# Deferred softmax normalisation in the differential-attention half: the map combine and the drain of its output bank

A Trainium2 kernel in raw Bass, reviewed for correctness before it was run.

## The reference

~~~python
import math
import jax, jax.numpy as jnp
from jax import lax
import numpy as np
D_MODEL = 1024
BATCH = 1
SEQ = 512
DEPTH = 1
CHUNK = 64
Q_BLOCK = 128
FOX_HEADS = 8
FOX_HEAD_DIM = 64
FOX_WIDTH = FOX_HEADS * FOX_HEAD_DIM
DIFF_HEADS = 4
DIFF_HALF_DIM = 64
DIFF_HEAD_DIM = 2 * DIFF_HALF_DIM
DIFF_WIDTH = DIFF_HEADS * DIFF_HEAD_DIM
MIX_WIDTH = FOX_WIDTH + DIFF_WIDTH
IN_COLS = 3 * FOX_WIDTH + FOX_HEADS + 3 * DIFF_WIDTH
PEER_HEADS = 8
PEER_N_KEYS = 128
PEER_N_EXPERTS = PEER_N_KEYS * PEER_N_KEYS
PEER_HALF_DIM = 128
PEER_QUERY_DIM = 2 * PEER_HALF_DIM
PEER_TOPK = 16
PEER_TOKEN_BLOCK = 128
RMS_EPS = 1e-6
kernel_name = "hybrid_fox_diffattn_peer_block"
def _rmsnorm(x, g):
    xf = x.astype(jnp.float32)
    y = xf * lax.rsqrt(jnp.mean(xf * xf, axis=-1, keepdims=True) + RMS_EPS)
    return (y * g.astype(jnp.float32)).astype(x.dtype)
def _alibi_slopes(n):
    return jnp.asarray([2.0 ** (-8.0 * (i + 1) / n) for i in range(n)], dtype=jnp.float32)
def _sweep(body, n_blocks):
    out = lax.map(body, jnp.arange(n_blocks))
    nb, b, h, qb, dv = out.shape
    return out.transpose(1, 0, 3, 2, 4).reshape(b, nb * qb, h * dv)
def _forgetting_attention(q, k, v, log_f):
    seq = q.shape[2]
    scale = FOX_HEAD_DIM ** -0.5
    c = jnp.cumsum(log_f, axis=-1)
    key_pos = jnp.arange(seq)
    def body(i):
        start = i * Q_BLOCK
        qb = lax.dynamic_slice_in_dim(q, start, Q_BLOCK, axis=2)
        cq = lax.dynamic_slice_in_dim(c, start, Q_BLOCK, axis=2)
        t = start + jnp.arange(Q_BLOCK)
        logits = (jnp.einsum('bhqd,bhkd->bhqk', qb, k).astype(jnp.float32) * scale
                  + (cq[..., :, None] - c[..., None, :]))
        mask = key_pos[None, :] <= t[:, None]
        p = jax.nn.softmax(jnp.where(mask, logits, -jnp.inf), axis=-1)
        return jnp.einsum('bhqk,bhkd->bhqd', p.astype(v.dtype), v)
    return _sweep(body, seq // Q_BLOCK)
def _differential_attention(q1, k1, q2, k2, v, lam, lambda_init, subln_g):
    seq = q1.shape[2]
    scale = DIFF_HALF_DIM ** -0.5
    slopes = _alibi_slopes(DIFF_HEADS)
    key_pos = jnp.arange(seq)
    def body(i):
        start = i * Q_BLOCK
        q1b = lax.dynamic_slice_in_dim(q1, start, Q_BLOCK, axis=2)
        q2b = lax.dynamic_slice_in_dim(q2, start, Q_BLOCK, axis=2)
        t = start + jnp.arange(Q_BLOCK)
        dist = jnp.abs(t[:, None] - key_pos[None, :]).astype(jnp.float32)
        alibi = -slopes[:, None, None] * dist[None]
        mask = (key_pos[None, :] // CHUNK) <= (t[:, None] // CHUNK)
        l1 = jnp.einsum('bhqd,bhkd->bhqk', q1b, k1).astype(jnp.float32) * scale + alibi
        l2 = jnp.einsum('bhqd,bhkd->bhqk', q2b, k2).astype(jnp.float32) * scale + alibi
        a1 = jax.nn.softmax(jnp.where(mask, l1, -jnp.inf), axis=-1)
        a2 = jax.nn.softmax(jnp.where(mask, l2, -jnp.inf), axis=-1)
        attn = a1 - lam * a2
        o = jnp.einsum('bhqk,bhkd->bhqd', attn.astype(v.dtype), v)
        return _rmsnorm(o, subln_g) * (1.0 - lambda_init)
    return _sweep(body, seq // Q_BLOCK)
def _peer(xn, w_q, sub_keys, u_tab, v_tab):
    b, s, d = xn.shape
    blocks = xn.reshape(-1, PEER_TOKEN_BLOCK, d)
    def body(xb):
        q = (xb @ w_q).reshape(PEER_TOKEN_BLOCK, PEER_HEADS, 2, PEER_HALF_DIM)
        sc = jnp.einsum('thpd,hpkd->thpk', q, sub_keys).astype(jnp.float32)
        s1, i1 = lax.top_k(sc[:, :, 0], PEER_TOPK)
        s2, i2 = lax.top_k(sc[:, :, 1], PEER_TOPK)
        cand = (s1[..., :, None] + s2[..., None, :]).reshape(PEER_TOKEN_BLOCK, PEER_HEADS, -1)
        cidx = (i1[..., :, None] * PEER_N_KEYS + i2[..., None, :]).reshape(PEER_TOKEN_BLOCK, PEER_HEADS, -1)
        top_s, pos = lax.top_k(cand, PEER_TOPK)
        eidx = jnp.take_along_axis(cidx, pos, axis=-1)
        g = jax.nn.softmax(top_s, axis=-1).astype(xb.dtype)
        u_sel = jnp.take(u_tab, eidx, axis=0)
        hid = jax.nn.gelu(jnp.einsum('thkd,td->thk', u_sel, xb), approximate=False) * g
        v_sel = jnp.take(v_tab, eidx, axis=0)
        return jnp.einsum('thk,thkd->td', hid, v_sel)
    return lax.map(body, blocks).reshape(b, s, d)
def setup_inputs(seed: int = 0) -> dict:
    key = jax.random.key(seed)
    ks = jax.random.split(key, 17)
    f32 = jnp.float32
    n = lambda k, shape, sc: jax.random.normal(k, shape, f32) * sc
    return {
        "x": n(ks[0], (BATCH, SEQ, D_MODEL), 1.0),
        "norm1_g": 1.0 + n(ks[1], (DEPTH, D_MODEL), 0.02),
        "w_in": n(ks[2], (DEPTH, D_MODEL, IN_COLS), D_MODEL ** -0.5),
        "b_f": 2.5 + n(ks[3], (DEPTH, FOX_HEADS), 0.5),
        "lambda_q1": n(ks[4], (DEPTH, DIFF_HALF_DIM), 0.1),
        "lambda_k1": n(ks[5], (DEPTH, DIFF_HALF_DIM), 0.1),
        "lambda_q2": n(ks[6], (DEPTH, DIFF_HALF_DIM), 0.1),
        "lambda_k2": n(ks[7], (DEPTH, DIFF_HALF_DIM), 0.1),
        "subln_g": 1.0 + n(ks[8], (DEPTH, DIFF_HEAD_DIM), 0.02),
        "w_out": n(ks[9], (DEPTH, MIX_WIDTH, D_MODEL), MIX_WIDTH ** -0.5),
        "norm2_g": 1.0 + n(ks[10], (DEPTH, D_MODEL), 0.02),
        "peer_w_q": n(ks[11], (DEPTH, D_MODEL, PEER_HEADS * PEER_QUERY_DIM), D_MODEL ** -0.5),
        "peer_sub_keys": n(ks[12], (DEPTH, PEER_HEADS, 2, PEER_N_KEYS, PEER_HALF_DIM), PEER_HALF_DIM ** -0.5),
        "peer_u": n(ks[13], (DEPTH, PEER_N_EXPERTS, D_MODEL), D_MODEL ** -0.5),
        "peer_v": n(ks[14], (DEPTH, PEER_N_EXPERTS, D_MODEL), 0.5),
        "final_g": 1.0 + n(ks[15], (D_MODEL,), 0.02),
    }
def reference(x, norm1_g, w_in, b_f, lambda_q1, lambda_k1, lambda_q2, lambda_k2,
              subln_g, w_out, norm2_g, peer_w_q, peer_sub_keys, peer_u, peer_v, final_g):
    b, s, _ = x.shape
    split_pts = np.cumsum([FOX_WIDTH, FOX_WIDTH, FOX_WIDTH, FOX_HEADS, DIFF_WIDTH, DIFF_WIDTH])
    h = x
    for layer in range(DEPTH):
        xn = _rmsnorm(h, norm1_g[layer])
        proj = xn @ w_in[layer]
        qa, ka, va, fa, qb, kb, vb = jnp.split(proj, split_pts, axis=-1)
        heads_a = lambda t: t.reshape(b, s, FOX_HEADS, FOX_HEAD_DIM).transpose(0, 2, 1, 3)
        log_f = jax.nn.log_sigmoid((fa + b_f[layer]).astype(jnp.float32)).transpose(0, 2, 1)
        out_a = _forgetting_attention(heads_a(qa), heads_a(ka), heads_a(va), log_f)
        heads_b = lambda t: t.reshape(b, s, DIFF_HEADS, DIFF_HEAD_DIM).transpose(0, 2, 1, 3)
        qb_h, kb_h, vb_h = heads_b(qb), heads_b(kb), heads_b(vb)
        lambda_init = 0.8 - 0.6 * math.exp(-0.3 * layer)
        lam = (jnp.exp(jnp.sum(lambda_q1[layer].astype(jnp.float32) * lambda_k1[layer].astype(jnp.float32)))
               - jnp.exp(jnp.sum(lambda_q2[layer].astype(jnp.float32) * lambda_k2[layer].astype(jnp.float32)))
               + lambda_init)
        out_b = _differential_attention(
            qb_h[..., :DIFF_HALF_DIM], kb_h[..., :DIFF_HALF_DIM],
            qb_h[..., DIFF_HALF_DIM:], kb_h[..., DIFF_HALF_DIM:],
            vb_h, lam, lambda_init, subln_g[layer])
        mixed = jnp.concatenate([out_a, out_b], axis=-1)
        h = h + mixed @ w_out[layer]
        hn = _rmsnorm(h, norm2_g[layer])
        h = h + _peer(hn, peer_w_q[layer], peer_sub_keys[layer], peer_u[layer], peer_v[layer])
    return _rmsnorm(h, final_g)
_drawn_inputs = setup_inputs
def setup_inputs(seed=0):
    import zlib
    import numpy as np
    out = dict(_drawn_inputs(seed))
    spreads = {}
    factors = {}
    for name, (base, spread) in spreads.items():
        noise = np.random.default_rng([zlib.crc32(name.encode()), seed]).standard_normal(out[name].shape)
        drawn = base * np.exp(spread * noise) if base else spread * noise
        out[name] = __import__('jax').numpy.asarray(drawn.astype(out[name].dtype))
    for name, factor in factors.items():
        out[name] = (out[name] * factor).astype(out[name].dtype)
    return out
~~~

## The kernel before

This version passed the check below.

Parts that the change does not touch are left out, as marked.

~~~python
import math
from contextlib import ExitStack
import concourse.bass as bass
from concourse import mybir
F32 = mybir.dt.float32
I32 = mybir.dt.int32
U32 = mybir.dt.uint32
ALU = mybir.AluOpType
ACT = mybir.ActivationFunctionType
AX = mybir.AxisListType.X
P = 128
HALF_BANK = 256
BANK = 512
EPS = 1e-6
BIG = 1e30
HUGE = 3e38
LAMBDA_INIT = 0.8 - 0.6 * math.exp(-0.3 * 0)
GROUPS = [[0], [1, 2, 3]]
HOSTS = 1
SHARE_ATTEND = [1.5, 2.2, 3.3, 4.4]
SHARE_ROWS = (3.6, 3.6)
SHARE_COLS = (1.0, 2.2)
EARLY_HEADS = 1
TURN_LAG, VALUES_LAG = 3, 4
COLS = 4
U_RING = 4
V_RING = 4
W_RING = 2
EARLY_PLACES = 6
EARLY_SLABS = 16
S_RING = 6
ROW_RING = 12
FOX = 512
# ... lines 34 to 43 left out
def build(nc, x, g1_cols, slabs, f_cols, b_f, lambda_q1, lambda_k1, lambda_q2, lambda_k2, subln_g,
          norm2_g, sub_cols, peer_u, peer_v, peer_uv, final_g, out):
    _, SEQ, D = x.shape
    KC = D // P
    FH = b_f.shape[1]
    HD = lambda_q1.shape[1]
    DH = subln_g.shape[1]
    NDH = D // 2 // DH
    FW = FH * HD
    TILES = SEQ // P
    K1 = P
    PH = sub_cols.shape[1] // (2 * P)
    TOPK = 16
    SLAB = HALF_BANK
    CHUNK = 64
    slopes = [2.0 ** (-8.0 * (i + 1) / NDH) for i in range(NDH)]
    HEADS = TILES * PH
    max_n = P * max(len(g) for g in GROUPS)
    in_kinds = []
    for kind, base in (("qa", 0), ("ka", FW), ("va", 2 * FW),
                       ("qb", 3 * FW + FH), ("kb", 4 * FW + FH), ("vb", 5 * FW + FH)):
        for c in range(0, FW, SLAB):
            in_kinds.append((kind, base + c, c))
    N_IN, N_OUT = len(in_kinds), (D // BANK) ** 2
    ITEMS = FH + NDH
    MAPS = FH + 2 * NDH
# ... lines 70 to 97 left out
    def share(p):
# ... lines 99 to 103 left out
        if kind in ("project", "query"):
# ... lines 105 to 107 left out
            return SHARE_ROWS[0] if by_rows else SHARE_COLS[0] + SHARE_COLS[1] * tiles
        return {"norm1": 4, "xT": 2, "forget": 6, "mix": 4, "mixT": 1, "turn": 1, "selq": 2, "norm2": 4, "hT": 2, "lambda": 1, "lamrow": 1, "keys": 1.0 * tiles}[kind]
    def woven(a, b):
        def placed(ps):
# ... lines 112 to 119 left out
    def pieces_of(g):
# ... lines 121 to 128 left out
        for t in tiles:
# ... lines 130 to 133 left out
            for s in range(steps_of(1)):
                dif += [("attend", t, 1, s)]
                if s == 2:
                    dif += [("mixT", g, t - 1, 1)] if t > tiles[0] else [("mixT", g, last, 0)]
            dif += [("mix", g, t)]
        ps += woven(fox, projections(g, N_IN // 2, N_IN))
        if g == 0:
# ... lines 141 to 161 left out
    GRP = TOPK // COLS
    SLOTS = HOSTS * PH * GRP
    GAPS = 2 * COLS + 1
# ... lines 165 to 167 left out
    AFTER = [[] for _ in range(SLOTS * GAPS)]
    total, at = sum(share(p) for p in later), 0.0
    for p in later:
        k = min(SLOTS * GAPS - 1, int(at / total * SLOTS * GAPS))
        searched = p[2] + p[1] * PH if p[0] == "keys" and (p[1] == 0 or p[2] == 0) else None
        assert searched is None or k < (searched - 1) * GRP * GAPS + 2 * COLS, p
        AFTER[k].append(p)
        at += share(p)
    ORDER = BEFORE + [p for ps in AFTER for p in ps]
    MM = []
    slab_order, slab_last_use = [], {}
    for p in ORDER:
        kind, slab_used = p[0], None
        if kind == "mixT":
            MM.append(("mixT", p[2], p[3]))
# ... lines 183 to 196 left out
        if kind == "query" and (len(GROUPS[p[1]]) > 1 or p[2] % 2 == 0):
            slab_used = (p[1], N_IN + N_OUT + p[2] // 2)
        if slab_used is not None:
            if slab_used not in slab_last_use:
                slab_order.append(slab_used)
            slab_last_use[slab_used] = len(MM) - 1
    mm_no = {name: i for i, name in enumerate(MM)}
    xs_no, xs_prev, reader = {}, {}, None
    for p in ORDER:
        if p[0] in ("norm1", "mix", "norm2"):
            kind, t = p[0], p[2]
            xs_no[(kind, t)] = len(xs_no) + 1
            xs_prev[(kind, t)] = reader
            if kind != "mix":
                reader = ("xT" if kind == "norm1" else "hT", t, 1)
    squares = {name: i + 1 for i, name in enumerate(n for n in xs_no if n[0] != "mix")}
    def mm_done(name):
        return mm_no[name] + 1
    ON_SCALAR = ("project", "turn", "mixT", "hT", "query", "keys")
    with ExitStack() as ctx:
        def sb(name, shape, dt=F32):
            return ctx.enter_context(nc.sbuf_tensor(name, shape, dt))
        def sem(name):
            return ctx.enter_context(nc.semaphore(name))
# ... lines 221 to 242 left out
        pT = map_mem[:, S_RING * SEQ:4 * D].rearrange("p (s n) -> p s n", s=2)
        mix = sb("mix", [P, D])
        staged = mix[:, FW:D].rearrange("p (a n) -> p a n", a=2)
        g2b = sb("g2b", [P, D])
        gfb = sb("gfb", [P, D])
# ... lines 248 to 263 left out
        lam_s = sb("lam_s", [1, 8])
        neglam = sb("neglam", [P, 1])
        stat = sb("stat", [P, 16])
        rstd2 = sb("rstd2", [P, TILES])
        negmax = sb("negmax", [P, MAPS])
        rowsum = sb("rowsum", [P, MAPS])
        rinv = sb("rinv", [P, MAPS])
        iota_i = sb("iota_i", [P, 16], I32)
        iota_f = sb("iota_f", [P, 16])
# ... lines 273 to 304 left out
        EARLY_ROWS, FREED_ROWS = 4, 8
        assert len(row_mem) == ROW_RING
        def bank(name):
            return ctx.enter_context(nc.psum_tensor(name, [P, BANK], F32))
# ... lines 309 to 311 left out
        tr_b = bank("tr")
        o_b = bank("o")
        x_in = [sem(f"x_in{t}") for t in range(TILES)]
        consts_in = sem("consts_in")
# ... lines 316 to 335 left out
        pv_done = sem("pv_done")
        o_drained = sem("o_drained")
        topk_step = sem("topk_step")
        gexp_done = sem("gexp_done")
# ... lines 340 to 368 left out
        HOSTED = HOSTS * PH * TOPK
# ... lines 370 to 378 left out
        TK = 28
        TK_IDX = 25
        TK_NEG = 26
        PARTS = 9
        FIN = 3
# ... lines 384 to 386 left out
        def _(sp):
# ... lines 388 to 402 left out
            for n in range(EARLY_PLACES - 1, N_IN):
                load_slab(n)
            sp.dma_start(g2b[:, :], norm2_g.broadcast_to([P, D])).then_inc(gains_in, 16)
            sp.dma_start(subkT[:, :, :].rearrange("p c n -> p (c n)"), sub_cols).then_inc(subk_in, 16)
            for n in range(N_IN, N_IN + N_OUT + 2):
                load_slab(n)
            for t in range(1, TILES):
                sp.dma_start(h[:, t, :], x[0, t * P:(t + 1) * P, :]).then_inc(x_in[t], 16)
            sp.dma_start(gfb[:, :], final_g.rearrange("(a n) -> a n", a=1).broadcast_to([P, D])).then_inc(out_done, 16)
            for n in range(N_IN + N_OUT + 2, len(slab_order)):
                load_slab(n)
# ... lines 414 to 418 left out
        def _(pool):
# ... lines 420 to 428 left out
            def gather_u(n, c):
                if n or c >= U_RING:
                    pool.wait_ge(dot_done, TOPK * n + c + 1 - U_RING)
                nc.gpsimd.indirect_dma_start(
                    out=u_ring[:, c % U_RING, :], out_offset=None, in_=peer_u[0],
                    in_offset=bass.IndirectOffsetOnAxis(ap=eidx[n % 3][:, c:c + 1], axis=0)).then_inc(u_in[c % U_RING], 16)
            def gather_v(n, c):
                if n or c >= V_RING:
                    pool.wait_ge(v_used, TOPK * n + c + 1 - V_RING)
                nc.gpsimd.indirect_dma_start(
                    out=v_ring[:, c % V_RING, :], out_offset=None, in_=peer_v[0],
                    in_offset=bass.IndirectOffsetOnAxis(ap=eidx[n % 3][:, c:c + 1], axis=0)).then_inc(v_in[c % V_RING], 16)
            def gather_row(n, c):
# ... lines 442 to 449 left out
                nc.gpsimd.indirect_dma_start(
                    out=row_mem[place], out_offset=None, in_=peer_uv,
                    in_offset=bass.IndirectOffsetOnAxis(ap=eidx[n % 3][:, c:c + 1], axis=0)).then_inc(row_in[place], 16)
            def numbers_of(n):
# ... lines 454 to 470 left out
        def _(pe):
# ... lines 472 to 502 left out
            def piece(kind, *p):
# ... lines 504 to 532 left out
                elif kind == "mixT":
                    g, t, hf = p
                    if hf == 0:
                        pe.wait_ge(o_drained, half_no[(t, 0)] + 1)
                    else:
                        pe.wait_ge(xs_ready, xs_no[("mix", t)])
                    transposes(("mixT", t, hf), lambda j: mix[:, (4 * hf + j) * P:(4 * hf + j + 1) * P])
                elif kind == "outproj":
                    g, sl, t = p
# ... lines 542 to 574 left out
            def attend(t, half, step):
# ... lines 576 to 600 left out
                if it in items:
# ... lines 602 to 604 left out
                    else:
                        pe.wait_ge(comb_done, NDH * t + it - FH + 1)
                    if k >= 1:
                        pe.wait_ge(tr_drained, k)
# ... lines 609 to 613 left out
                if it in items:
                    k = item_no[(t, it)]
                    pe.wait_ge(tr_drained, k + 1)
                    if it == items[0] and half_no[(t, half)] > 0:
                        pe.wait_ge(o_drained, half_no[(t, half)])
                    w = HD if it < FH else DH
                    col = HD * it if it < FH else DH * (it - FH)
                    vcol = col if it < FH else FW + col
                    for q in range(t + 1):
                        last = nc.tensor.matmul(o_b[:, col:col + w], pT[:, k % 2, q * P:(q + 1) * P], v_all[:, q, vcol:vcol + w],
                                                start=(q == 0), stop=(q == t))
                    last.then_inc(pv_done, 1)
# ... lines 626 to 649 left out
        def _(act):
# ... lines 651 to 655 left out
            def four(b):
                return b[:, :].rearrange("p (c n) -> p c n", c=4)
            def root(dst, src, scale, count=None):
                asked[0] += 1
                given[0] += 1
                act.wait_ge(norm_ask, asked[0])
                nc.scalar.activation(dst, src, ACT.Sqrt, scale=scale, bias=eps[:, 0:1]).then_inc(act_norm, 1)
            def norm_rows(kind, t, st):
                if xs_prev[(kind, t)] is not None:
                    act.wait_ge(mm_full, mm_done(xs_prev[(kind, t)]))
                if xs_no[(kind, t)] > 1:
# ... lines 667 to 674 left out
            def piece(kind, *p):
# ... lines 676 to 678 left out
                elif kind == "norm2":
                    act.wait_ge(*emptied(("outproj", p[0], N_OUT - 1, p[1])))
                    norm_rows(kind, p[1], 4)
                elif kind == "mix":
                    root(stat[:, 12:12 + NDH], stat[:, 8:8 + NDH], 1.0 / DH)
                elif kind == "project":
                    g, sl, q = p
# ... lines 686 to 690 left out
                    elif knd in ("va", "vb"):
                        col += FW if knd == "vb" else 0
                        nc.scalar.activation(v_all[:, GROUPS[g][q], col:col + SLAB], bk[:, 0:SLAB], ACT.Copy).then_inc(mm_copied, 1)
                    else:
# ... lines 695 to 756 left out
                elif kind == "attend":
# ... lines 758 to 761 left out
                    if it in items:
                        for m in maps_of(it):
# ... lines 764 to 766 left out
                            nc.scalar.activation(s, s, ACT.Exp, scale=-1.0, bias=negmax[:, m:m + 1],
                                                 accum_out=rowsum[:, m:m + 1]).then_inc(exp_done, 1)
                    it = items[0] + step - TURN_LAG
                    if it in items:
# ... lines 771 to 786 left out
                    nc.scalar.activation(diag[:, c, :], ident[:, :], ACT.Copy,
                                         scale=coef[:, par, g0 + c:g0 + c + 1]).then_inc(diag_done, 1)
            def fin_rt(t):
                act.wait_ge(fin_step, FIN * t + 1)
                nc.scalar.activation(stat[:, 7:8], stat[:, 6:7], ACT.Sqrt, scale=1.0 / D, bias=eps[:, 0:1]).then_inc(fin_root, 1)
            act.wait_ge(eps_ready, 1)
            act.wait_ge(pool_const, 6)
            for p_ in BEFORE:
                piece(*p_)
            gate_exp(0)
            for tile in range(HOSTS):
                for n in range(PH * tile, PH * tile + PH):
                    for grp in range(GRP):
                        for gap in range(GAPS):
                            if gap == 2 * COLS - 2:
                                gelu(n, n % 2, grp * COLS)
                            for p_ in pieces_in(n, grp, gap):
                                piece(*p_)
                        if tile and n == PH * tile and grp == 0:
                            fin_rt(tile - 1)
                        if grp == 2:
                            gate_exp(n + 1)
            for n in range(PH * HOSTS, HEADS):
                for grp in range(GRP):
                    peer_group(n, n % 2, grp * COLS)
                    if n % PH == 0 and grp == 0:
                        fin_rt(n // PH - 1)
                    if grp == 2 and n + 1 < HEADS:
                        gate_exp(n + 1)
            fin_rt(TILES - 1)
        @block.vector
        def _(dve):
            chain = [0]
            rooted = [0]
            handed = [0]
            def link(ins):
                chain[0] += 1
                ins.then_inc(dve_chain, 1)
                dve.wait_ge(dve_chain, chain[0])
            def from_act(ins, steps=1):
                ins.then_inc(norm_ask, 1)
                rooted[0] += steps
                dve.wait_ge(act_norm, rooted[0])
            def mm_wait(name):
                dve.wait_ge(mm_full, mm_done(name))
                return mm[mm_no[name] % len(mm)]
            def four(b):
                return b[:, :].rearrange("p (c n) -> p c n", c=4)
            def norm_root():
                rooted[0] += 1
                dve.wait_ge(act_norm, rooted[0])
            def piece(kind, *p):
                if kind == "norm1":
                    g, t = p
                    dve.wait_ge(x_in[t], 16)
                    norm_root()
                    link(nc.vector.reciprocal(stat[:, 2:3], stat[:, 1:2]))
                    nc.vector.tensor_scalar(xs[:, :], h[:, t, :], stat[:, 2:3], None, ALU.mult).then_inc(xs_ready, 1)
                elif kind == "xT":
                    g, t = p
                    j = GROUPS[g].index(t)
                    if j == 0 and g > 0:
                        dve.wait_ge(mm_full, mm_done(("query", g - 1, 2 * PH - 1)))
                    for hf in range(2):
                        bk = mm_wait(("xT", t, hf))
                        nc.vector.tensor_tensor(out=actT[:, 4 * hf:4 * hf + 4, j * P:(j + 1) * P], in0=four(bk),
                                                in1=g1c[:, 4 * hf:4 * hf + 4].unsqueeze(2).broadcast_to([P, 4, P]),
                                                op=ALU.mult).then_inc(mm_drained, 1)
                elif kind == "forget":
                    g, = p
                    n, t0 = P * len(GROUPS[g]), P * GROUPS[g][0]
                    dve.wait_ge(consts_in, 16 * 7)
                    bk = mm_wait(("forget", g))
                    nc.vector.tensor_scalar(z_f[:, 0:n], bk[0:FH, 0:n], bf[:, 0:1], None, ALU.add).then_inc(mm_drained, 1)
                    dve.wait_ge(*emptied(("forget", g)))
                    from_act(nc.vector.scalar_tensor_tensor(out=e_f[:, 0:n], in0=z_f[:, 0:n], scalar=-1.0, in1=z_f[:, 0:n],
                                                            op0=ALU.mult, op1=ALU.max), 2)
                    link(nc.vector.scalar_tensor_tensor(out=z_f[:, 0:n], in0=z_f[:, 0:n], scalar=0.0, in1=e_f[:, 0:n],
                                                        op0=ALU.min, op1=ALU.subtract))
                    init = 0.0 if t0 == 0 else c_all[:, t0 - 1:t0]
                    link(nc.vector.tensor_tensor_scan(c_all[:, t0:t0 + n], ones[0:FH, :].broadcast_to([FH, n]), z_f[:, 0:n],
                                                      init, ALU.mult, ALU.add))
                    for lo in (0, HD):
                        link(nc.vector.tensor_scalar(caug[lo:lo + FH, t0:t0 + n], c_all[:, t0:t0 + n], -1.0, None, ALU.mult))
                elif kind == "selq":
                    g, t = p
                    if t > 0:
                        dve.wait_ge(sc_full, map_no[(t - 1, FH - 1)] + 1)
                    for lo in (0, HD):
                        nc.vector.tensor_tensor(out=selq[lo + 32:lo + 32 + FH, :, :],
                                                in0=c_all[:, t * P:(t + 1) * P].unsqueeze(1).broadcast_to([FH, FH, P]),
                                                in1=ident[0:FH, 0:FH].unsqueeze(2).broadcast_to([FH, FH, P]),
                                                op=ALU.mult).then_inc(selq_ready, 1)
                elif kind == "lambda":
                    link(nc.vector.tensor_tensor(out=lam_in[:, 0:2, :], in0=lam_in[:, 0:2, :], in1=lam_in[:, 2:4, :], op=ALU.mult))
                    from_act(nc.vector.tensor_reduce(lam_s[0:1, 0:2], lam_in[:, 0:2, :], AX, ALU.add))
                    link(nc.vector.tensor_tensor(out=lam_s[0:1, 5:6], in0=lam_s[0:1, 3:4], in1=lam_s[0:1, 2:3], op=ALU.subtract))
                    link(nc.vector.tensor_scalar(sub_c[:, :], sub_c[:, :], 1.0 - LAMBDA_INIT, None, ALU.mult))
                    nc.vector.tensor_scalar(lam_s[0:1, 4:5], lam_s[0:1, 5:6], LAMBDA_INIT, None, ALU.subtract).then_inc(dve_const, 1)
                elif kind == "lamrow":
                    bk = mm_wait(("lamrow",))
                    nc.vector.tensor_copy(neglam[:, :], bk[:, 0:1]).then_inc(mm_drained, 1)
                    dve.wait_ge(*emptied(("lamrow",)))
                elif kind == "attend":
                    attend(*p)
                elif kind == "mix":
                    g, t = p
                    dve.wait_ge(pv_done, item_no[(t, ITEMS - 1)] + 1)
                    if t > 0:
                        dve.wait_ge(mm_full, mm_done(("mixT", t - 1, 1)))
                    nc.vector.tensor_copy(mix[:, FW:D], o_b[:, :]).then_inc(o_drained, 1)
                    dve.wait_ge(o_drained, half_no[(t, 1)] + 1)
                    if xs_prev[("mix", t)] is not None:
                        dve.wait_ge(mm_full, mm_done(xs_prev[("mix", t)]))
                    link(nc.vector.tensor_tensor(out=xs[:, 0:FW], in0=mix[:, FW:D], in1=mix[:, FW:D], op=ALU.mult))
                    from_act(nc.vector.tensor_reduce(stat[:, 8:8 + NDH], xs[:, 0:FW].rearrange("p (a n) -> p a n", a=NDH),
                                                     AX, ALU.add))
                    link(nc.vector.reciprocal(rinv[:, 0:NDH], stat[:, 12:12 + NDH]))
                    mb = mix[:, FW:D].rearrange("p (a n) -> p a n", a=NDH)
                    nc.vector.tensor_tensor(out=mb, in0=mb, in1=rinv[:, 0:NDH].unsqueeze(2).broadcast_to([P, NDH, DH]),
                                            op=ALU.mult).then_inc(xs_ready, 1)
                elif kind == "outproj":
                    g, sl, t = p
                    bk = mm_wait((kind, *p))
                    if sl >= N_OUT // 2:
                        dve.wait_ge(*emptied(("outproj", g, sl - N_OUT // 2, t)))
                    hs = h[:, t, sl % 2 * BANK:(sl % 2 + 1) * BANK]
                    nc.vector.tensor_tensor(out=hs, in0=bk[:, :], in1=hs, op=ALU.add).then_inc(mm_drained, 1)
                elif kind == "norm2":
                    g, t = p
                    dve.wait_ge(*emptied(("outproj", g, N_OUT - 1, t)))
                    norm_root()
                    if t == 0:
                        dve.wait_ge(gains_in, 16)
                    link(nc.vector.reciprocal(rstd2[:, t:t + 1], stat[:, 5:6]))
                    nc.vector.scalar_tensor_tensor(out=xs[:, :], in0=h[:, t, :], scalar=rstd2[:, t:t + 1], in1=g2b[:, :],
                                                   op0=ALU.mult, op1=ALU.mult).then_inc(xs_ready, 1)
            def attend(t, half, step):
                nk = P * (t + 1)
                items = items_of(half)
                it = items[0] + step
                if it in items:
                    for m in maps_of(it):
                        k = map_no[(t, m)]
                        dve.wait_ge(sc_full, k + 1)
                        if k >= S_RING:
                            t0, m0 = map_list[k - S_RING]
                            dve.wait_ge(tr_full, item_no[(t0, item_of(m0))] + 1)
                        strip, scale = (causal, -1.0) if m < FH else (dist, slopes[(m - FH) // 2])
                        nc.vector.tensor_tensor_reduce(out=s_maps[:, k % S_RING, 0:nk], in0=sc_b[k % len(sc_b)][:, 0:nk],
                                                       in1=strip[:, SEQ - nk:SEQ], scale=scale, scalar=HUGE,
                                                       op0=ALU.add, op1=ALU.min, accum_out=negmax[:, m:m + 1]).then_inc(sc_drained, 1)
                it = items[0] + step - 1
                if half == 1 and it in items:
                    m1, m2 = maps_of(it)
                    dve.wait_ge(exp_done, map_no[(t, m2)] + 1)
                    link(nc.vector.reciprocal(rinv[:, m1:m2 + 1], rowsum[:, m1:m2 + 1]))
                    link(nc.vector.tensor_scalar(rinv[:, m2:m2 + 1], rinv[:, m2:m2 + 1], neglam[:, 0:1], None, ALU.mult))
                    s1 = s_maps[:, map_no[(t, m1)] % S_RING, 0:nk]
                    s2 = s_maps[:, map_no[(t, m2)] % S_RING, 0:nk]
                    link(nc.vector.tensor_scalar(s2, s2, rinv[:, m2:m2 + 1], None, ALU.mult))
                    nc.vector.scalar_tensor_tensor(out=s1, in0=s1, scalar=rinv[:, m1:m1 + 1], in1=s2,
                                                   op0=ALU.mult, op1=ALU.add).then_inc(comb_done, 1)
                if half == 0 and step == steps_of(0) - 1:
                    dve.wait_ge(pv_done, item_no[(t, FH - 1)] + 1)
                    link(nc.vector.reciprocal(rinv[:, 0:FH], rowsum[:, 0:FH]))
                    if t > 0:
                        dve.wait_ge(mm_full, mm_done(("mixT", t - 1, 0)))
                    nc.vector.tensor_tensor(out=mix[:, 0:FW].rearrange("p (a n) -> p a n", a=FH),
                                            in0=o_b[:, :].rearrange("p (a n) -> p a n", a=FH),
                                            in1=rinv[:, 0:FH].unsqueeze(2).broadcast_to([P, FH, HD]),
                                            op=ALU.mult).then_inc(o_drained, 1)
            def after_topk(n, k):
                dve.wait_ge(topk_step, TK * n + k)
            def topk_first(n, par):
                dve.wait_ge(*emptied(("keys", n % PH, n // PH)))
                def after(k):
                    after_topk(n, k)
                s1 = [key_sc[:, n, 0:K1], key_sc[:, n, K1:2 * K1]]
                for q in range(2):
                    nc.vector.max(tk_v[:, q, 0:8], s1[q]).then_inc(topk_step, 1)
                for q in range(2):
                    after(q + 1)
                    nc.vector.match_replace(tk_w[:, q, :], tk_v[:, q, 0:8], s1[q], -HUGE).then_inc(topk_step, 1)
                for q in range(2):
                    nc.vector.max_index(tk_i[:, q, 0:8], tk_v[:, q, 0:8], s1[q]).then_inc(topk_step, 1)
                for q in range(2):
                    after(q + 3)
                    nc.vector.max(tk_v[:, q, 8:16], tk_w[:, q, :]).then_inc(topk_step, 1)
                for q in range(2):
                    after(q + 7)
                    nc.vector.max_index(tk_i[:, q, 8:16], tk_v[:, q, 8:16], tk_w[:, q, :]).then_inc(topk_step, 1)
                nc.vector.tensor_tensor(out=cand[:, :, :], in0=tk_v[:, 0, :].unsqueeze(2).broadcast_to([P, TOPK, TOPK]),
                                        in1=tk_v[:, 1, :].unsqueeze(1).broadcast_to([P, TOPK, TOPK]),
                                        op=ALU.add).then_inc(topk_step, 1)
                after(10)
                nc.vector.tensor_copy(tk_if[:, :, :], tk_i[:, :, :]).then_inc(topk_step, 1)
            def topk_second(n, par, part):
                def after(k):
                    after_topk(n, k)
                cf = cand[:, :, :].rearrange("p a b -> p (a b)")
                wf_ = cand_w[:, :, :].rearrange("p a b -> p (a b)")
                if part == 0:
                    after(11)
                    nc.vector.max(top_v[:, 0:8], cf).then_inc(topk_step, 1)
                elif part == 1:
                    after(13)
                    nc.vector.match_replace(wf_, top_v[:, 0:8], cf, -HUGE).then_inc(topk_step, 1)
                    nc.vector.max_index(top_p[:, 0:8], top_v[:, 0:8], cf).then_inc(topk_step, 1)
                elif part == 2:
                    after(14)
                    nc.vector.max(top_v[:, 8:16], wf_).then_inc(topk_step, 1)
                elif part == 3:
                    after(16)
                    nc.vector.max_index(top_p[:, 8:16], top_v[:, 8:16], wf_).then_inc(topk_step, 1)
                elif part == 4:
                    after(17)
                    nc.vector.tensor_scalar(top_hl[:, 0, :], top_p[:, :], 4, None, ALU.logical_shift_right).then_inc(topk_step, 1)
                    nc.vector.tensor_scalar(top_hl[:, 1, :], top_p[:, :], 15, None, ALU.bitwise_and).then_inc(topk_step, 1)
                elif part == 5:
                    after(19)
                    nc.vector.tensor_copy(top_hlf[:, :, :], top_hl[:, :, :]).then_inc(topk_step, 1)
                elif part == 6:
                    after(20)
                    nc.vector.tensor_tensor(out=onehot[:, :, :], in0=top_hlf[:, :, :].rearrange("p a b -> p (a b)").unsqueeze(2).broadcast_to([P, 2 * TOPK, TOPK]),
                                            in1=iota_f[:, :].unsqueeze(1).broadcast_to([P, 2 * TOPK, TOPK]),
                                            op=ALU.is_equal).then_inc(topk_step, 1)
                elif part == 7:
                    for q in range(2):
                        after(21)
                        oh = onehot[:, q * TOPK:(q + 1) * TOPK, :]
                        nc.vector.tensor_tensor(out=oh, in0=oh, in1=tk_if[:, q, :].unsqueeze(1).broadcast_to([P, TOPK, TOPK]),
                                                op=ALU.mult).then_inc(topk_step, 1)
                else:
                    after(23)
                    nc.vector.tensor_reduce(picked[:, :, :].rearrange("p a b -> p (a b)"), onehot[:, :, :], AX, ALU.add).then_inc(topk_step, 1)
                    after(24)
                    if n >= 3:
                        dve.wait_ge(v_used, TOPK * (n - 2))
                    nc.vector.scalar_tensor_tensor(out=eidx[n % 3][:, :], in0=picked[:, 0, :], scalar=float(K1), in1=picked[:, 1, :],
                                                   op0=ALU.mult, op1=ALU.add).then_inc(topk_step, 1)
                    nc.vector.tensor_scalar(gneg[:, :], top_v[:, 0:1], -1.0, None, ALU.mult).then_inc(topk_step, 1)
            def topk_gates(n, par):
                def after(k):
                    after_topk(n, k)
                dve.wait_ge(gexp_done, n + 1)
                nc.vector.reciprocal(gsum[:, :], gsum[:, :]).then_inc(topk_step, 1)
                after(27)
                nc.vector.tensor_scalar(gate[:, par, :], gexp[:, :], gsum[:, 0:1], None, ALU.mult).then_inc(topk_step, 1)
                after(28)
            def dot(n, par, c):
                dve.wait_ge(u_in[c % U_RING], 16 * (TOPK // U_RING) * n + 16 * (c // U_RING + 1))
                nc.vector.tensor_tensor_reduce(out=u_ring[:, c % U_RING, :], in0=u_ring[:, c % U_RING, :], in1=hn[:, :],
                                               scale=1.0, scalar=0.0, op0=ALU.mult, op1=ALU.add,
                                               accum_out=hid[:, par, c:c + 1]).then_inc(dot_done, 1)
            def row_dots(n, par, g0):
                for c in range(g0, g0 + COLS):
                    place, lap = row_place(n, c)
                    dve.wait_ge(row_in[place], 16 * lap)
                    nc.vector.tensor_tensor_reduce(out=u_row(n, c), in0=u_row(n, c), in1=hn[:, :],
                                                   scale=1.0, scalar=0.0, op0=ALU.mult, op1=ALU.add,
                                                   accum_out=hid[:, par, c:c + 1]).then_inc(dot_done, 1)
            def coefs(n, par, g0):
                dve.wait_ge(gelu_done, GRP * n + g0 // COLS + 1)
                nc.vector.tensor_tensor(out=coef[:, par, g0:g0 + COLS], in0=gel[:, par, g0:g0 + COLS],
                                        in1=gate[:, par, g0:g0 + COLS], op=ALU.mult).then_inc(coef_done, 1)
            def add_row(n, par, c):
                dve.wait_ge(v_in[c % V_RING], 16 * (TOPK // V_RING) * n + 16 * (c // V_RING + 1))
                dve.wait_ge(coef_done, GRP * n + c // COLS + 1)
                if n or c:
                    dve.wait_ge(v_used, TOPK * n + c)
                ht = h[:, n // PH, :]
                nc.vector.scalar_tensor_tensor(out=ht, in0=v_ring[:, c % V_RING, :], scalar=coef[:, par, c:c + 1], in1=ht,
                                               op0=ALU.mult, op1=ALU.add).then_inc(v_used, 1)
            def hn_tile(t):
                ht = h[:, t, :] if isinstance(t, int) else h[:, bass.ds(t, 1), :].rearrange("p a n -> p (a n)")
                rt = rstd2[:, t:t + 1] if isinstance(t, int) else rstd2[:, bass.ds(t, 1)]
                nc.vector.scalar_tensor_tensor(out=hn[:, :], in0=ht, scalar=rt, in1=g2b[:, :], op0=ALU.mult, op1=ALU.mult).then_inc(hn_ready, 1)
                dve.wait_ge(hn_ready, t + 1)
            def fin_tile(t):
# ... lines 1067 to 1075 left out
                nc.vector.tensor_tensor_reduce(out=xs[:, :], in0=fin[:, :], in1=fin[:, :], scale=1.0, scalar=0.0,
                                               op0=ALU.mult, op1=ALU.add, accum_out=stat[:, 6:7]).then_inc(fin_step, 1)
                dve.wait_ge(fin_root, t + 1)
                nc.vector.reciprocal(fin_inv[:, :], stat[:, 7:8]).then_inc(fin_step, 1)
                dve.wait_ge(fin_step, FIN * t + 2)
                nc.vector.scalar_tensor_tensor(out=fin[:, :], in0=fin[:, :], scalar=fin_inv[:, 0:1], in1=gfb[:, :],
                                               op0=ALU.mult, op1=ALU.mult).then_inc(fin_step, 1)
            nc.vector.memset(ones[:, :], 1.0)
            nc.vector.memset(ones_row[:, :], 1.0)
            nc.vector.memset(eps[:, :], EPS).then_inc(eps_ready, 1)
            nc.vector.memset(selq[:, :, :], 0.0)
            link(nc.vector.memset(caug[:, :], 0.0))
            dve.wait_ge(pool_const, 6)
            for lo in (0, HD):
                nc.vector.memset(caug[lo + 32:lo + 40, :], 1.0)
                nc.vector.tensor_copy(selq[lo:lo + FH, :, :], ident[0:FH, 0:FH].unsqueeze(2).broadcast_to([FH, FH, P]))
            nc.vector.tensor_copy(iota_f[:, :], iota_i[:, :])
            link(nc.vector.tensor_copy(dist[:, :], fin[:, 0:SEQ].bitcast(I32)))
            link(nc.vector.scalar_tensor_tensor(out=dist[:, :], in0=dist[:, :], scalar=-1.0, in1=dist[:, :], op0=ALU.mult, op1=ALU.max))
            link(nc.vector.tensor_scalar(dist[0:CHUNK, SEQ - CHUNK:SEQ], dist[0:CHUNK, SEQ - CHUNK:SEQ], BIG, None, ALU.add))
            dve.wait_ge(g1_in, 16)
            for p_ in BEFORE:
# ... lines 1098 to 1113 left out
            for tile in range(HOSTS):
# ... lines 1115 to 1142 left out
                for half in range(2):
                    link(nc.vector.memset(acc[half][:, :], 0.0))
            for n in range(PH * HOSTS, HEADS):
                t, par = n // PH, n % 2
# ... lines 1147 to 1164 left out
_TABLES = ('peer_u', 'peer_v')
_INS = ['x', 'g1_cols', 'slabs', 'f_cols', 'b_f', 'lambda_q1', 'lambda_k1', 'lambda_q2', 'lambda_k2', 'subln_g',
        'norm2_g', 'sub_cols', 'peer_u', 'peer_v', 'peer_uv', 'final_g']
def kernel(**inputs):
# ... lines 1169 to 1181 left out
    for name in _INS:
        a = _np.ascontiguousarray(given[name])
        arrays[f"in_{name}_dram"] = a
        args.append(nc.dram_tensor(f"in_{name}_dram", a.shape, _mybir.dt.from_np(a.dtype), kind="ExternalInput").ap())
    shape = inputs['x'].shape
    args.append(nc.dram_tensor("out_0_dram", shape, _mybir.dt.from_np(_np.dtype('float32')), kind="ExternalOutput").ap())
# ... lines 1188 to 1191 left out
~~~

## The change

The two exponentiated maps of a differential head were both scaled by their reciprocal row sums before the value matmul, which took one full-width pass over the second map plus a combining pass. The change factors the first map's 1/rowsum out. The combine becomes one pass, `s1 + s2 * (rowsum1 * neglam / rowsum2)`, and the factored 1/rowsum1 is applied when the output bank is drained into `mix`, as the forgetting-attention half already does. This removes one [P, nk] VectorE instruction per head and tile, and replaces a plain PSUM copy with a multiply.

~~~diff
--- before.py
+++ after.py
@@ -893,9 +893,13 @@
                     g, t = p
                     dve.wait_ge(pv_done, item_no[(t, ITEMS - 1)] + 1)
                     if t > 0:
                         dve.wait_ge(mm_full, mm_done(("mixT", t - 1, 1)))
-                    nc.vector.tensor_copy(mix[:, FW:D], o_b[:, :]).then_inc(o_drained, 1)
+                    link(nc.vector.reciprocal(rinv[:, FH:MAPS], rowsum[:, FH:MAPS]))
+                    firsts = rinv[:, FH:MAPS].rearrange("p (a b) -> p a b", b=2)[:, :, 0:1]
+                    nc.vector.tensor_tensor(out=mix[:, FW:D].rearrange("p (a n) -> p a n", a=NDH),
+                                            in0=o_b[:, :].rearrange("p (a n) -> p a n", a=NDH),
+                                            in1=firsts.broadcast_to([P, NDH, DH]), op=ALU.mult).then_inc(o_drained, 1)
                     dve.wait_ge(o_drained, half_no[(t, 1)] + 1)
                     if xs_prev[("mix", t)] is not None:
                         dve.wait_ge(mm_full, mm_done(xs_prev[("mix", t)]))
                     link(nc.vector.tensor_tensor(out=xs[:, 0:FW], in0=mix[:, FW:D], in1=mix[:, FW:D], op=ALU.mult))
@@ -939,14 +943,14 @@
                 it = items[0] + step - 1
                 if half == 1 and it in items:
                     m1, m2 = maps_of(it)
                     dve.wait_ge(exp_done, map_no[(t, m2)] + 1)
-                    link(nc.vector.reciprocal(rinv[:, m1:m2 + 1], rowsum[:, m1:m2 + 1]))
-                    link(nc.vector.tensor_scalar(rinv[:, m2:m2 + 1], rinv[:, m2:m2 + 1], neglam[:, 0:1], None, ALU.mult))
+                    link(nc.vector.reciprocal(rinv[:, m2:m2 + 1], rowsum[:, m2:m2 + 1]))
+                    link(nc.vector.scalar_tensor_tensor(out=rinv[:, m1:m1 + 1], in0=rowsum[:, m1:m1 + 1], scalar=neglam[:, 0:1],
+                                                        in1=rinv[:, m2:m2 + 1], op0=ALU.mult, op1=ALU.mult))
                     s1 = s_maps[:, map_no[(t, m1)] % S_RING, 0:nk]
                     s2 = s_maps[:, map_no[(t, m2)] % S_RING, 0:nk]
-                    link(nc.vector.tensor_scalar(s2, s2, rinv[:, m2:m2 + 1], None, ALU.mult))
-                    nc.vector.scalar_tensor_tensor(out=s1, in0=s1, scalar=rinv[:, m1:m1 + 1], in1=s2,
+                    nc.vector.scalar_tensor_tensor(out=s1, in0=s2, scalar=rinv[:, m1:m1 + 1], in1=s1,
                                                    op0=ALU.mult, op1=ALU.add).then_inc(comb_done, 1)
                 if half == 0 and step == steps_of(0) - 1:
                     dve.wait_ge(pv_done, item_no[(t, FH - 1)] + 1)
                     link(nc.vector.reciprocal(rinv[:, 0:FH], rowsum[:, 0:FH]))
~~~

## The check

The check is the build for the chip, then a run in the instruction-level simulator with its race detector on. The run must end, and the outputs must be finite and agree with the reference within bounds. The ways it can end:

A. it passes
B. a data race: two accesses to the same memory (SBUF, PSUM or DRAM) that nothing orders, a PSUM bank conflict among them
C. a semaphore race: a wait that different increments can meet, or an increment or clear that is not ordered with a wait and can change what the wait sees
D. deadlock or hang: instructions wait on each other for ever, whether the build finds the cycle, the simulator stops, or the run times out
E. NaN or inf turns up in an output or on the way
F. wrong values: finite, but they differ from the reference by more than the check allows
G. a read of memory that was never written or still holds another tile's data, or an access out of bounds
H. the build refuses the kernel: no space, an operand or instruction that the hardware rules do not allow, or a check of the builder such as low-precision accumulation
I. the chip stops the program with an error

## The review, before the run

**Algebra.** The old result was (s1/r1 + neglam·s2/r2)V. The new bank holds (s1 + neglam·(r1/r2)·s2)V and the drain multiplies by 1/r1, so the two are equal. The in-place `scalar_tensor_tensor` computes `(in0*scalar)+in1` with `in0=s2`, `in1=s1`, so the factor lands on the second map. The RMS step reads `mix[:, FW:D]` only after the drain has scaled it, so `EPS` acts on the same magnitude as before.

**Indices.** FH=8, NDH=4 and MAPS=16. `slopes[(m - FH) // 2]` and the old slice `m1:m2 + 1` place the maps of head a at 8+2a and 9+2a. `rinv[:, FH:MAPS]` split with `b=2` and sliced `[:, :, 0:1]` gives columns 8, 10, 12, 14, which are the m1 columns. These broadcast to [P, 4, 128] against `o_b` viewed as [P, 4, 128]. The value matmul writes head a at `DH * (it - FH)`, the same order.

**`rinv`, same-engine hazards.** The Trainium skill page "VectorE: DVE Perf Modes" says program order does not protect a read of the preceding instruction's small result.
- The reciprocal of m2, the coefficient into m1 and the reciprocal in `mix` are all wrapped in `link`, which waits on `dve_chain`.
- The unlinked reader is the combine, which reads `rinv[:, m1:m1 + 1]`. The reciprocal in `mix` overwrites that column. Before it stands `dve.wait_ge(pv_done, item_no[(t, ITEMS - 1)] + 1)`. `pv_done` follows `tr_drained`, which follows the transposes that waited on `comb_done`, so every combine has finished.
- The drain's read of columns 8..15 is closed by `dve.wait_ge(o_drained, half_no[(t, 1)] + 1)` before the next tile writes them.
- The later `rinv[:, 0:NDH]` writes touch columns 0..3 only.

**`rowsum`, the place of least trust.** Its lifetime is now longer: `mix` reads columns 8..15 after all heads are done, while ScalarE rewrites them through `accum_out=rowsum[:, m:m + 1]` in the next tile. All eight columns are complete by then, because VectorE waited on `exp_done` for each head's second map. For the next tile, `dif` lists all attend steps of t, then `("mix", g, t)`, then the steps of t+1. An exponential of t+1 needs that map's `sc_drained`, which comes from a VectorE reduction issued after `mix`. The reciprocal that reads `rowsum` has been waited for by `link`. The forgetting half uses columns 0..7.

**`s_maps`.** s2 is now read only by the combine and is no longer rewritten by VectorE. Its slot is reused after `tr_full` for that item, which follows `comb_done`. `exp_done` for m2 covers both maps, since m1 is exponentiated earlier on the same engine.

**`o_b` and `mix`.** The drain still adds exactly one to `o_drained`. PE waits for `half_no[(t, half)]` before overwriting the bank. The write to `mix` stays behind the wait on `("mixT", t - 1, 1)`. There is one PSUM tensor input and one SBUF input, within the one-PSUM-input rule of the skill page "PSUM — Partial Sum Buffer".

**Counts.** Links per head fall from three to two, and `mix` gains one. `chain[0]` is counted as the code is emitted, so waits follow. `comb_done` still rises by one per head. No new cross-engine wait exists, so no cycle can form.

**Build.** `[:, :, 0:1]` then `broadcast_to` expands a unit dimension, as `ones[0:FH, :].broadcast_to` does. Steps 2 and 0 in a three-dimensional fp32 operand are ordinary. [P, 1] operands were already in use.

**Numerics.** The row maximum contributes exp(0)=1, so each row sum lies between 1 and at most 512. r1/r2 is therefore bounded by 512, with no zero divisor. Everything visible in the path is fp32, and the rounding change is near 1e-7 relative. A PEER top-k swap from that is possible but unlikely to matter. `neglam` is set and waited for in `lamrow`, and was already used at this point.

Chances: A 0.93, B 0.02, C 0.005, D 0.005, E 0.005, F 0.02, G 0.005, H 0.01, I 0.

Forecast: A.

## The result

The version passed the check. It also gave the right result on a Trainium2 chip.

## An earlier try

An earlier version of this change failed with a data race:

~~~text
RaceCondition: Single-core race (core 0)
READ(mix) without proper synchronization with prior op WRITE(mix) which is DVE instruction #80, but this READ is only synchronized with DVE instructions through #79.
Prior Instruction I-7977 : DVE TensorTensor wait:S[dve_chain]>=22 out=[dt.float32@mix_set+512:[[1024, 128], [1, 512]]] in=[dt.float32@o_set:[[512, 128], [1, 512]], dt.float32@rinv_set+8:[[16, 128], [2, 4], [0, 128]]] op=AluOpType.mult  update:S[o_drained]++1
Current Instruction I-7979 : DVE TensorTensor wait:S[mm_full]>=2 out=[dt.float32@xs_set:[[1024, 128], [1, 512]]] in=[dt.float32@mix_set+512:[[1024, 128], [1, 512]], dt.float32@mix_set+512:[[1024, 128], [1, 512]]] op=AluOpType.mult  update:S[dve_chain]++1
~~~

From that version to this one:

~~~diff
--- before.py
+++ after.py
@@ -893,18 +893,19 @@
                     g, t = p
                     dve.wait_ge(pv_done, item_no[(t, ITEMS - 1)] + 1)
                     if t > 0:
                         dve.wait_ge(mm_full, mm_done(("mixT", t - 1, 1)))
                     link(nc.vector.reciprocal(rinv[:, FH:MAPS], rowsum[:, FH:MAPS]))
                     firsts = rinv[:, FH:MAPS].rearrange("p (a b) -> p a b", b=2)[:, :, 0:1]
                     nc.vector.tensor_tensor(out=mix[:, FW:D].rearrange("p (a n) -> p a n", a=NDH),
                                             in0=o_b[:, :].rearrange("p (a n) -> p a n", a=NDH),
                                             in1=firsts.broadcast_to([P, NDH, DH]), op=ALU.mult).then_inc(o_drained, 1)
+                    dve.wait_ge(o_drained, half_no[(t, 1)] + 1)
                     if xs_prev[("mix", t)] is not None:
                         dve.wait_ge(mm_full, mm_done(xs_prev[("mix", t)]))
                     link(nc.vector.tensor_tensor(out=xs[:, 0:FW], in0=mix[:, FW:D], in1=mix[:, FW:D], op=ALU.mult))
                     from_act(nc.vector.tensor_reduce(stat[:, 8:8 + NDH], xs[:, 0:FW].rearrange("p (a n) -> p a n", a=NDH),
                                                      AX, ALU.add))
                     link(nc.vector.reciprocal(rinv[:, 0:NDH], stat[:, 12:12 + NDH]))
                     mb = mix[:, FW:D].rearrange("p (a n) -> p a n", a=NDH)
                     nc.vector.tensor_tensor(out=mb, in0=mb, in1=rinv[:, 0:NDH].unsqueeze(2).broadcast_to([P, NDH, DH]),
                                             op=ALU.mult).then_inc(xs_ready, 1)
~~~

## Which parts matter

Each of these was run through the same check:

- the change without its part at lines 897 to 897 (from `nc.vector.tensor_copy(mix[:, FW:D], o_b[:, :]).then_inc(o_drained, 1)`) of the kernel before: passed the check
- the change without its part at lines 943 to 948 (from `link(nc.vector.reciprocal(rinv[:, m1:m2 + 1], rowsum[:, m1:m2 + 1]))`) of the kernel before: gave wrong values ("output 0 (1, 512, 1024): relative error 3.353e-02 (under 2e-2 is asked for); farthest at (0, 349, 27): -0.23679864406585693 for -0.6849640607833862")

## Why

**The drained half of `mix`.** The new drain is a VectorE multiply that writes `mix[:, FW:D]`, and the squaring instruction that reads it comes soon after on the same engine. They are ordered by the line between them, `dve.wait_ge(o_drained, half_no[(t, 1)] + 1)`, which waits for the increment on the drain itself.

The earlier try had the same drain without that wait, and the race detector stopped it. The reader was "only synchronized with DVE instructions through #79" while the writer was "DVE instruction #80". Program order on one engine did not count, and neither did the `mm_full` wait that remained, because that counts matmul work. In that version nothing else waited for the drain before the read.

**The reciprocals.** The drain reads `rinv` right after the new reciprocal writes it, and `link(...)` puts a `dve_chain` wait in between. The printed race report shows that wait on the drain: `wait:S[dve_chain]>=22`. In the combine, the reciprocal for m2 and the coefficient stored at m1 are linked in the same way. Dropping one of these links should give the same kind of report; not run.

**The columns.** The earlier report prints the drain's operand as `rinv_set+8:[[16, 128], [2, 4], [0, 128]]`. That is columns 8, 10, 12 and 14, each repeated 128 times: the m1 column of each of the four heads. Its other input is the whole of `o`, whose heads lie 128 columns apart.

**Reuse across tiles.** The reciprocal in `mix` overwrites the m1 coefficients only after `dve.wait_ge(pv_done, item_no[(t, ITEMS - 1)] + 1)`, by which time the combines have been consumed. It also reads `rowsum[:, FH:MAPS]`. By the piece order, the VectorE reductions that feed the next tile's exponentials of the differential maps come after `("mix", g, t)`. Some of the ScalarE waits are in left-out lines; the clean run covers them.

**The numbers.** The bank holds s1·V + neglam·(r1/r2)·s2·V, and the drain multiplies by 1/r1, which restores the old sum. The weight between the two maps is set in the combine; the drain only applies one positive factor per row and head.

The partial runs show how differently the two edits matter:
- With the new combine and the old `tensor_copy` drain, the check passed. The next step is an RMS norm per row and head, so a missing 1/r1 almost cancels. The larger values only make `EPS` weigh less.
- With the old combine and the new drain, a sum that is already normalised is multiplied by a further 1/r1, and the check failed at 3.353e-02 against 2e-2. An RMS norm without epsilon would cancel this too. The likely cause is that the values become small enough for `EPS`, added as the bias of the `Sqrt`, to matter. A changed PEER expert choice may then enlarge the error. Neither step was measured.

**What is not settled.** The check is weak evidence that the drain's factor is right. If the slice had taken the m2 columns, the factor would be 1/r2, which is also positive per row and head and might well pass; not run. The argument for the right columns is the printed access pattern and the algebra, not the pass. The speed gain is not shown either.

## On a chip

A simulator pass leaves open real timing on the chip, where the skill page "VectorE: DVE Perf Modes" reports measured stale reads between neighbouring VectorE instructions with no semaphore between them. Here the result states that the version was also right on a Trainium2 chip; it does not say how many runs or inputs that covers.

## The review in hindsight

The forecast of A was right. The deciding steps were the algebra, together with the walk over `rinv` and `rowsum` that found a `link` or a semaphore wait for each new reader.

There are two real gaps. The review quotes `dve.wait_ge(o_drained, half_no[(t, 1)] + 1)` only as closing "The drain's read of columns 8..15". The same line also orders the write of `mix` before the squaring that reads it, and that is the pair the earlier try raced on. For that pair the review says only that the RMS step "reads `mix[:, FW:D]` only after the drain has scaled it", without naming what makes it so. It named `rowsum` as the place of least trust, while the earlier failure was on `mix`.

The review also noted that `EPS` acts on the same magnitude as before, but did not go on to say that the RMS norm nearly cancels a positive factor per row and head as long as `EPS` stays small beside the mean square. The `mix` code shows the square, the reduction per head and the multiply by the reciprocal root. From these one could see before any run that the check hardly tests a drain factor that leaves the values large beside `EPS`, and that shrinking the values brings `EPS` into play.

## What to carry to other kernels

When a copy on one engine is replaced by arithmetic, check that the wait between it and the next reader on that same engine is still there: the earlier try lost exactly that wait and raced. When a scale factor is moved to a place just before a normalisation, remember that the check may hardly see it: leaving the factor out passed here, while applying it to a sum already normalised failed. Confirm such a factor by its columns and its algebra, and look at the size of the values against the epsilon.
